# A change to a kernel

A Trainium2 kernel in Tile for eight cores. Each change is traced through the code before it is run; then its result is given, and at the end why.

## The inputs

From the reference program:

~~~python
D_MODEL = 1024
BATCH = 1
SEQ = 256
DEPTH = 1
CHUNK = 64
MEM_LEN = 256
CONV_DIM = D_MODEL
CONV_WIDTH = 3
SB_HEADS = 16
SB_HEAD_DIM = 64
SB_DIM = SB_HEADS * SB_HEAD_DIM
SB_BLOCK = 128
X_HEADS = 4
X_HEAD_DIM = 256
X_DIM = X_HEADS * X_HEAD_DIM
N_BRANCH = 3
D_FF = 4 * D_MODEL
EPS = 1e-6
IN_SPLITS = [CONV_DIM, CONV_DIM, CONV_DIM, SB_DIM, SB_DIM, SB_DIM, X_DIM, N_BRANCH * D_MODEL]
IN_COLS = int(sum(IN_SPLITS))
DEPTH_2 = 2
FOX_HEADS = 8
FOX_HEAD_DIM = 64
FOX_WIDTH = FOX_HEADS * FOX_HEAD_DIM
RET_HEADS = 4
RET_HEAD_DIM = 128
RET_WIDTH = RET_HEADS * RET_HEAD_DIM
MIX_WIDTH = FOX_WIDTH + RET_WIDTH
IN_COLS_2 = 3 * FOX_WIDTH + FOX_HEADS + 4 * RET_WIDTH
D_FF_2 = 4 * D_MODEL
Q_BLOCK = 128
RET_CHUNK = 128
ROPE_BASE = 10000.0
LN_EPS = 1e-5
GN_EPS = 1e-5
DEEPNORM_ALPHA = (2 * DEPTH_2) ** 0.25
DEEPNORM_BETA = (8 * DEPTH_2) ** -0.25
_drawn_inputs = setup_float32
def setup_float32(seed=0):
    out = dict(first_inputs(seed))
    for name, value in second_inputs(seed + 1).items():
        if name != "x":
            out[name + "_2"] = value
    return out
def setup_float32(seed=0):
    import zlib
    import numpy as np
    out = dict(_drawn_inputs(seed))
    spreads = {}
    factors = {'g_mix': 2.689,
     'g_mem': 8.0,
     'q_norm_g': 8.0,
     'k_norm_g': 8.0,
     'g_mlp': 3.034,
     'ret_gn_g_2': 8.0}
    for name, (base, spread) in spreads.items():
        noise = np.random.default_rng([zlib.crc32(name.encode()), seed]).standard_normal(out[name].shape)
        drawn = base * np.exp(spread * noise) if base else spread * noise
        out[name] = __import__('jax').numpy.asarray(drawn.astype(out[name].dtype))
    for name, factor in factors.items():
        out[name] = (out[name] * factor).astype(out[name].dtype)
    return out
def setup_inputs():
    return {k: jnp.asarray(v).astype(jnp.bfloat16) for k, v in setup_float32(0).items()}
~~~

## The kernel

This version passes the check below. Parts that the changes do not touch are left out, as marked.

~~~python
import numpy as np
from concourse import mybir
import concourse.bass as bass
A8 = ("core_a", "core_b", "hbm")
BF = mybir.dt.bfloat16
HF = mybir.dt.float16
F32 = mybir.dt.float32
ACT = mybir.ActivationFunctionType
OP = mybir.AluOpType
AX = mybir.AxisListType
ALPHA = (2 * 2) ** 0.25
def input_shard_spec():
    col = (None, None, A8)
    return {
        "w_conv_out": col, "w_sb_out": col, "w_x_out": col, "w_out": col,
        "w_up": col, "w_down": (None, A8, None),
        "w_out_2": col, "w_ff1_2": col, "w_ff2_2": (None, A8, None),
        "conv_w": col, "g_mlp": (None, A8), "b_forget_2": (None, A8),
        "ret_gn_g_2": (None, ("core_a", "core_b"), "hbm"),
    }
def _consts():
    i = np.arange(128)
    s, t = i[:, None], i[None, :]
    ident = (s == t).astype(np.float32)
    mask01 = (s < t).astype(np.float32)
    tri = -(s >= t).astype(np.float32)
    nones = -np.ones((128, 128), np.float32)
    perm = np.zeros((128, 128), np.float32)
    for m in range(64):
        perm[m + 64, m] = -1.0
        perm[m, m + 64] = 1.0
    half = 64
    inv = 10000.0 ** (-np.arange(half, dtype=np.float32) / half)
    ang = np.arange(256, dtype=np.float32)[:, None] * inv[None, :]
    cos = np.concatenate([np.cos(ang).T, np.cos(ang).T], 0)
    sin = np.concatenate([np.sin(ang).T, np.sin(ang).T], 0)
    ch = np.concatenate([ident, -nones, mask01, tri, nones, perm], 1)
    cr = np.concatenate([cos, sin], 1)
    foxneg = np.where(t > s, -1e30, 0.0)
    sbneg = np.where(s >= t, -1e30, 0.0)
    cbb = np.concatenate([ident, foxneg, sbneg], 1)
    cf = np.concatenate([(s <= t).astype(np.float32), np.ones((128, 128))], 1).astype(np.float32)
    dec = np.zeros((4, 128, 384), np.float32)
    for h in range(4):
        lg = np.log(1.0 - 2.0 ** (-5.0 - h))
        d0 = (t - s).astype(np.float64)
        d1 = d0 + 128
        b0 = np.where(d0 >= 0, np.exp(lg * np.maximum(d0, 0)), 0.0)
        b1 = np.exp(lg * d1)
        dec[h] = np.concatenate([b0, b1, b0], 1) * (128 ** -0.5)
    return ch, cr, cbb, cf, dec
def kernel(tc, ins, outs):
    import ml_dtypes
    nc = tc.nc
    out = outs[0]
    G = [list(range(8))]
    ch_np, cr_np, cbb_np, cf_np, dec_np = _consts()
    ch_d = nc.inline_tensor(ch_np.astype(np.float16), name="chf")
    cr_d = nc.inline_tensor(cr_np.astype(np.float16), name="crf")
    cbb_d = nc.inline_tensor(cbb_np.astype(ml_dtypes.bfloat16), name="cbf")
# ... lines 61 to 64 left out
    with es:
# ... lines 66 to 71 left out
        pm = es.enter_context(tc.tile_pool(name="pm", bufs=4, space=bass.MemoryType.PSUM))
        pa = es.enter_context(tc.tile_pool(name="pa", bufs=4, space=bass.MemoryType.PSUM))
        def W(name, shape, dt=BF, tag=None):
            return wp.tile(shape, dt, name=name, tag=tag or name)
        def T(name, shape, dt=F32, bufs=None, tag=None):
            if tag is None:
                if dt == F32 and list(shape) == [128, 256]:
                    tag, bufs = "f256", 8
                elif dt == F32 and shape[-1] in (384, 512) or list(shape) == [128, 2, 256] and dt == F32:
                    tag, bufs = "f512", 4
                elif shape[-1] <= 2:
                    bufs = bufs or 2
                else:
                    bufs = min(bufs or 2, 2)
            return tp.tile(shape, dt, name=name, tag=tag or name, **({"bufs": bufs} if bufs else {}))
        cnt = [0]
        def PM(shape, dt=F32):
            cnt[0] += 1
            return pm.tile(shape, dt, name="pm%d" % cnt[0], tag="mm")
        def PA(shape, dt=F32):
            cnt[0] += 1
            return pa.tile(shape, dt, name="pa%d" % cnt[0], tag="acc")
        def R(name, shape, dt=HF, tag=None):
            return ap_.tile(shape, dt, name=name, tag=tag or name)
        V, S, P, gp, sy = nc.vector, nc.scalar, nc.tensor, nc.gpsimd, nc.sync
        Uag = [R("uag%d" % i, [128, 8, 256]) for i in range(3)]
        Mag = R("mag", [128, 8, 256])
        X1ag = R("x1ag", [128, 8, 256])
        Sag = [R("sag%d" % i, [9, 512], F32) for i in range(3)]
        Sag = Sag + Sag[1:]
        PAg = R("pag", [128, 8, 256], BF)
        X2ag = [Uag[2], Uag[0]]
# ... lines 104 to 106 left out
        odd = pid % 2
        vec1 = W("vec1", [64, 128])
        vec2 = W("vec2", [32, 128])
        V.memset(vec1[:], 0.0)
        V.memset(vec2[:], 0.0)
        xt = T("xt", [128, 2, 1024], BF, bufs=4, tag="b4")
        xv = ins["x"][0].rearrange("(a p) n -> p a n", p=128)
        cbb = W("cbb", [128, 384])
        S.dma_start(out=xt[:, 0, :], in_=xv[:, 0, :])
        gp.dma_start(out=vec1[0:8, :], in_=ins["g_mix"][0].rearrange("(k p) -> k p", p=128))
        S.dma_start(out=cbb[:, 0:128], in_=cbb_d[:, 0:128])
        S.dma_start(out=xt[:, 1, :], in_=xv[:, 1, :])
        S.dma_start(out=cbb[:, 128:384], in_=cbb_d[:, 128:384])
        cb = W("cb", [128, 768], HF)
        gp.dma_start(out=cb[:], in_=ch_d[:, :])
        ident_b, foxneg, sbneg = cbb[:, 0:128], cbb[:, 128:256], cbb[:, 256:384]
        ident, ones_h, mask01, tri, nones, perm = [cb[:, i * 128:(i + 1) * 128] for i in range(6)]
        rows = {"g_mix": (0, 0)}
        nr = [8, 0]
        def vrow(name, ap, n, grp, w=128, eng=gp):
            vec = (vec1, vec2)[grp]
            eng.dma_start(out=vec[nr[grp]:nr[grp] + n, 0:w], in_=ap)
            rows[name] = (grp, nr[grp])
            nr[grp] += n
        vrow("g_mem", ins["g_mem"][0].rearrange("(k p) -> k p", p=128), 8, 0)
        vrow("qn", ins["q_norm_g"][0].rearrange("(k p) -> k p", p=128), 2, 0)
        vrow("kn", ins["k_norm_g"][0].rearrange("(k p) -> k p", p=128), 2, 0)
        vrow("conv_w", ins["conv_w"][0], 3, 0)
        vrow("g_mlp", ins["g_mlp"][:, :], 1, 0)
        w_in = ins["w_in"][0]
        def wsl(name, src, c0, n, eng=sy):
            t = W(name, [128, 8, n], tag={"w_sq": "s2a", "w_sk": "s2b", "w_sv": "s3", "w_ch": "s2c"}.get(name))
            eng.dma_start(out=t[:], in_=src[:, bass.ds(c0, n)].rearrange("(k p) n -> p k n", p=128))
            return t
# ... lines 141 to 145 left out
        sy.dma_start(out=mt[:], in_=mv_)
# ... lines 147 to 154 left out
        sy.dma_start(out=xl[:], in_=ins["x"][0][:, bass.ds(pid * 128, 128)].rearrange("(a p) n -> p a n", p=128))
        def wout(name, src, tag=None):
            t = W(name, [128, 8, 128], tag=tag)
            sy.dma_start(out=t[:], in_=src.rearrange("(p j) n -> p j n", p=128))
            return t
        def gate(t):
            gp.memset(t[0:1, 0, 0:1], 0.0)
        def wup(name, src, tag):
            t = W(name, [128, 8, 512], tag=tag)
            gate(t)
            for h in range(2):
                sy.dma_start(out=t[:, :, h * 256:(h + 1) * 256], in_=src[:, h * 256:(h + 1) * 256].rearrange("(p j) n -> p j n", p=128))
            return t
        def wdown(name, src, tag):
            t = W(name, [128, 4, 1024], tag=tag)
            gate(t)
            for h in range(2):
                sy.dma_start(out=t[:, :, h * 512:(h + 1) * 512], in_=src[:, h * 512:(h + 1) * 512].rearrange("(k p) n -> p k n", p=128))
            return t
        w_yo = {}
        for i in (1, 2, 0):
            w_yo[i] = wout("w_yo%d" % i, ins[("w_conv_out", "w_sb_out", "w_x_out")[i]][0])
        w_o = wout("w_o", ins["w_out"][0])
        for nm in ("ln1_g_2", "ln1_b_2", "ln2_g_2", "ln2_b_2"):
            vrow(nm, ins[nm][:, bass.ds(pid * 128, 128)], 2, 1, eng=sy)
        gbr = W("gbr", [1, 256])
        sy.dma_start(out=gbr[:, 0:128], in_=ins["ln2_g_2"][1:2, bass.ds(pid * 128, 128)])
        sy.dma_start(out=gbr[:, 128:256], in_=ins["ln2_b_2"][1:2, bass.ds(pid * 128, 128)])
# ... lines 183 to 194 left out
        d2 = [{}, {}]
        def pj(t, l, c0, n):
            sy.dma_start(out=t, in_=ins["w_in_2"][l][:, bass.ds(c0, n)].rearrange("(p j) n -> p j n", p=128))
        def load_ret(l):
            d = d2[l]
            d["rk"] = W("rk%d" % l, [128, 8, 128], tag="s2c" if l else "w_cc")
            gate(d["rk"])
            pj(d["rk"][:], l, 2056 + hd * 128, 128)
            d["rq"] = W("rq%d" % l, [128, 8, 128], tag="s2b" if l else "w_cb")
            gate(d["rq"])
            pj(d["rq"][:], l, 1544 + hd * 128, 128)
        def load_tok(l):
            d = d2[l]
            t = d["tok"] = W("tok%d" % l, [128, 8, 257], tag="s3" if l else "w_k")
            gate(t)
            pj(t[:, :, 0:64], l, 1024 + pid * 64, 64)
            pj(t[:, :, 64:128], l, 2568 + hd * 128 + (1 - odd) * 64, 64)
            pj(t[:, :, 128:192], l, 2568 + hd * 128 + odd * 64, 64)
            pj(t[:, :, 192:256], l, 3080 + pid * 64, 64)
            pj(t[:, :, 256:257], l, 1536 + pid, 1)
        def load_fqk(l):
            d = d2[l]
            d["fqk"] = W("fqk%d" % l, [128, 8, 128], tag="s2a" if l else "w_g0")
            gate(d["fqk"])
            pj(d["fqk"][:, :, 0:64], l, pid * 64, 64)
            pj(d["fqk"][:, :, 64:128], l, 512 + pid * 64, 64)
        def load_mlp(l):
            d = d2[l]
            t = d["o"] = W("wo2_%d" % l, [128, 8, 128], tag="w_g2" if l else "w_g1")
            gate(t)
            sy.dma_start(out=t[:], in_=ins["w_out_2"][l].rearrange("(p j) n -> p j n", p=128))
            d["f1"] = wup("wf1_%d" % l, ins["w_ff1_2"][l], "wup_a" if l else "wup_b")
            d["f2"] = wdown("wf2_%d" % l, ins["w_ff2_2"][l], "wdn_a" if l else "wdn_b")
        onesb = W("onesb", [128, 1])
        V.memset(onesb[:], 1.0)
        ones9 = W("ones9", [9, 128], F32)
        V.memset(ones9[:], 1.0)
        eps5 = W("eps5", [128, 1], F32)
        V.memset(eps5[:], 1e-5)
        zero = W("zero", [128, 1], F32)
        V.memset(zero[:], 0.0)
        one = W("one", [128, 1], F32)
        V.memset(one[:], 1.0)
        mhalf = W("mhalf", [128, 2], F32)
        V.memset(mhalf[:], -0.5)
        one11 = W("one11", [1, 128])
        V.memset(one11[:], 1.0)
# ... lines 242 to 248 left out
        fkA = W("fkA", [97, 256], HF)
        def act(o, i, f, bias=None, scale=1.0, **kw):
            S.activation(o, i, f, bias=bias if bias is not None else zero[0:i.shape[0], :], scale=scale, **kw)
        def copyS(o, i, scale=1.0):
            S.activation(o, i, ACT.Copy, scale=scale)
        def mm(o, l, r, start, stop):
            P.matmul(o, l, r, start=start, stop=stop, skip_group_check=True)
        def preload():
            w_ = T("pre", [128, 1], F32, bufs=1)
            act(w_[:], one[:], ACT.Exp)
        vt1 = W("vt1", [128, 64], F32)
        vt2 = W("vt2", [128, 32], F32)
        def vcol(name, k=0):
            g, c = rows[name]
            return (vt1, vt2)[g][:, c + k:c + k + 1]
        for i, e in enumerate((1e-6, 1e-5, 1e-5)):
            gp.memset(Sag[i][:, 0:256], 0.0)
            gp.memset(Sag[i][:, 256:512], e)
        gp.memset(z2[:], 0.0)
        gp.memset(zt[:], 0.0)
        gp.memset(fqA[:], 0.0)
        gp.memset(fqA[64:65, :], 16.0)
        gp.memset(fqA[96:97, :], 16.0)
        cc = es.enter_context(tc.collective(
            replica_groups=G, shared_outs=[t[:] for t in Uag + [Mag, X1ag, PAg]] + [t[0:8, :] for t in Sag[:3]], sems=30))
        semi = [0]
        def bcast(sends, acq, after=None):
            s = cc.sems[semi[0]]
            semi[0] += 1
            tot = 0
            for o, i, pat in sends:
                tot += cc.remote_dma_broadcast_einops(o, i, remote_sem=s, **pat)
            if after:
                after()
            cc.wait_inc(s, tot, acquire=[a for a in acq])
        AGP = dict(repeat="R (a b) f -> S (R a) b f", sizes={"b": 8})
        def ag(dst, src, after=None):
            bcast([(dst, src, AGP)], [dst], after)
        def keep_warm(t, n):
            ps = PM([128, 256])
            for _ in range(n):
                mm(ps[:], ident, t, True, True)
        def diag_bc(col2):
            ps = PM([128, 256])
            for a in range(2):
                dg = T("dg", [128, 128], HF, bufs=4, tag="dg")
                V.tensor_scalar(dg[:], ident, col2[:, a:a + 1], None, OP.mult)
                mm(ps[:, a * 128:(a + 1) * 128], ones_h, dg[:], True, True)
            return ps
        def proj(w, x, n0=0, n=128, po=0, ps=None, stop=True):
            ps = PM([128, 256]) if ps is None else ps
            for k in range(8):
                mm(ps[po:po + n, 0:256] if len(ps.shape) == 2 else ps, w[:, k, n0:n0 + n], x[:, k, :], k == 0, stop and k == 7)
            return ps
        def transpose_in(tok, gname, name, engs):
            xg = T(name, [128, 8, 256], HF, bufs=4, tag="b4")
            for kk in range(2):
# ... lines 306 to 339 left out
        def sb_z(ps, hp, first, last):
            mm(ps[:, 0:256], kT[hp, 0:128], qT[hp, :], first, last)
            mm(ps[:, 256:384], kT[hp, 128:256], qT[hp, 128:256], False, last)
# ... lines 343 to 439 left out
        rq = T("rqx", [128, 2], F32, bufs=1)
# ... lines 441 to 443 left out
        ch = T("ch", [128, 256], F32, bufs=1)
# ... lines 445 to 459 left out
        pbs, nbs, sms = [], [], []
# ... lines 461 to 500 left out
        ag(Uag[2][:], oX[:])
        uC = R("uC", [128, 256])
        V.tensor_tensor(uC[:], cb_ps[:], y[:], OP.mult)
        hold = {}
        def up1():
            hold["w_up"] = wup("w_up", ins["w_up"][0], "wup_a")
        ag(Uag[0][:], uC[:], up1)
        gt = R("gt", [128, 3, 256], F32)
        for i in range(3):
# ... lines 510 to 532 left out
        def gate3(t):
            gp.memset(t[0:1, 0:1], 0.0)
# ... lines 535 to 546 left out
        def dn1():
            hold["w_dn"] = wdown("w_dn", ins["w_down"][0], "wdn_a")
# ... lines 549 to 551 left out
        def stats_send(xgs, xf, ln, dst, after=None):
            xs = T("xs", [128, 2, 256], BF, bufs=2)
            act(xs[:, 1, :], xf, ACT.Square)
            if ln:
                V.tensor_copy(xs[:, 0, :], xf)
            else:
                gp.memset(xs[:, 0, :], 0.0)
            st_ps = PM([1, 512])
            mm(st_ps[:], mean1[:], xs[:].rearrange("p a f -> p (a f)"), True, True)
            st = T("st", [1, 512], F32, bufs=1)
            copyS(st[:], st_ps[:])
            sg = Sag[sidx[0]]
            sidx[0] += 1
            sends = [(sg[0:8, :], st[:], dict(repeat="R p f -> S (R p) f"))]
            if dst is not None:
                sends = [(dst[:], xgs, AGP)] + sends
            bcast(sends, ([dst[:]] if dst is not None else []) + [sg[0:8, :]], after)
            return sg
        def ln_a(sg, mean=True):
            m_ps = PM([128, 2, 2])
            for q in range(0 if mean else 1, 2):
                for a in range(2):
                    P.matmul(m_ps[:, q, a:a + 1], sg[:, q * 256 + a * 128:q * 256 + (a + 1) * 128], ones9[:, 0:1], start=True, stop=True)
            if not mean:
                r1 = T("r1", [128, 2], F32, bufs=1)
                V.reciprocal(r1[:], m_ps[:, 1, :])
                return r1
            nmu = T("tnm", [128, 2], F32)
            V.tensor_scalar(nmu[:], m_ps[:, 0, :], -1.0, None, OP.mult)
            v = T("tvar", [128, 2], F32)
            V.tensor_tensor(v[:], nmu[:], nmu[:], OP.mult)
            V.scalar_tensor_tensor(v[:], m_ps[:, 1, :], 1.0, v[:], OP.mult, OP.subtract)
            rs = T("trs", [128, 2], F32)
            gp.tensor_tensor(rs[:], v[:], mhalf[:], OP.pow)
            return nmu, v, rs
        def ln_b(st):
            nmu, v, rs = st
            V.tensor_copy(zt[:, :, 0], nmu[:])
            V.tensor_tensor(zt[:, :, 32], v[:], rs[:], OP.mult)
            z_ps = PM([33, 256], HF)
            for a in range(2):
                P.transpose(z_ps[:, a * 128:(a + 1) * 128], zt[:, a, :], ident)
            ms = T("ms", [33, 256], HF, bufs=2)
            V.tensor_copy(ms[:], z_ps[:])
            return ms
        def ln_c(st, sg):
            r_ps = diag_bc(st[2])
            rstd = T("rstd", [128, 256], F32)
            copyS(rstd[:], r_ps[:])
            u_ps = PM([128, 256])
            P.matmul(u_ps[:], ones9[:], sg[:, 0:256], start=True, stop=True)
            mu = T("mu", [128, 256], F32)
            copyS(mu[:], u_ps[:])
            return mu, rstd
        def colsum(z, w, n, name):
            ps = PM([33, n])
            for j in range(8):
                mm(ps[:], z[:, j, :], w[:, j, 0:n], j == 0, j == 7)
            t = T(name, [33, n], HF, bufs=1)
            V.tensor_copy(t[:], ps[:])
            return t
        def mlp(xag, w1, w2_, cs, sg, wait_fn, after=None):
            hid = T("hid", [128, 4, 256], BF, bufs=1)
            ups = [PM([128, 2, 256]) for _ in range(2)]
            st = ms = None
            def up(m):
                for j in range(8):
                    mm(ups[m // 2][:, m % 2, :], w1[:, j, m * 128:(m + 1) * 128], xag[:, j, :], j == 0 and m % 2 == 0, j == 7 and cs is None)
            def evac(i):
                rl = T("rl", [128, 2, 256], F32)
                act(rl[:], ups[i][:], ACT.Relu)
                V.tensor_tensor(hid[:, 2 * i:2 * i + 2, :], rl[:], rl[:], OP.mult)
            def corr(m):
                mm(ups[m // 2][:, m % 2, :], cs[:, m * 128:(m + 1) * 128], ms[:], False, True)
            up(0)
            if cs is not None:
                st = ln_a(sg)
            up(1)
            if cs is None:
                evac(0)
                st = ln_a(sg, False)
            up(2)
            if cs is not None:
                ms = ln_b(st)
            up(3)
            if cs is not None:
                for m in range(4):
                    corr(m)
                    if m == 1:
                        evac(0)
            evac(1)
            part = T("part", [128, 8, 256], BF, bufs=4, tag="b4")
            accs = [PA([128, 2, 256]) for _ in range(4)]
            for n in range(8):
                for k in range(2):
                    mm(accs[n % 4][:, n // 4, :], w2_[:, k, n * 128:(n + 1) * 128], hid[:, k, :], k == 0 and n < 4, False)
            for n in range(8):
                for k in range(2, 4):
                    mm(accs[n % 4][:, n // 4, :], w2_[:, k, n * 128:(n + 1) * 128], hid[:, k, :], False, k == 3)
                if n % 2:
                    V.tensor_copy(part[:, n, :], accs[n % 4][:, n // 4, :])
                else:
                    copyS(part[:, n, :], accs[n % 4][:, n // 4, :])
            bcast([(PAg[:], part[:], dict(rearrange="R p S f -> S p R f"))], [PAg[:]], after)
            wait_fn(st)
            ps = PM([128, 256])
            for r in range(8):
                mm(ps[:], ident_b, PAg[:, r, :], r == 0, r == 7)
            return ps
        ps = PM([128, 256])
        for j in range(8):
            mm(ps[:], w_o[:, j, :], Mag[:, j, :], j == 0, j == 7)
        xgs = T("xgs", [128, 256], HF)
        V.scalar_tensor_tensor(xgs[:], ps[:], gh[:], x0g[:], OP.mult, OP.add)
        x1 = R("x1", [128, 256], F32)
        V.scalar_tensor_tensor(x1[:], ps[:], 0.5, x0[:], OP.mult, OP.add)
        def l0a():
            load_ret(0)
            load_tok(0)
        sg = stats_send(xgs[:], x1[:], False, X1ag, l0a)
        keep_warm(xgs[:], 8)
        bfb = W("bfb", [128, 2], F32)
        gnt = W("gnt", [128, 2], F32)
        gbt = [W("gb1_0", [128, 8, 33]), W("gb1_1", [128, 8, 33]), W("gb2_0", [128, 8, 33])]
        GB = {}
        def setup_late():
# ... lines 678 to 697 left out
            V.tensor_scalar(gnt[:], gn_ps[:], 0.5, None, OP.mult)
        def ga_col(nm, l):
            i = ("ln1_g_2", "ln1_b_2", "ln2_g_2", "ln2_b_2").index(nm)
            return GB["a"][:, 2 * i + l:2 * i + l + 1]
        r2m = R("r2m", [128, 256], F32)
        def wait0(r1):
            r_ps = diag_bc(r1)
            copyS(r2m[:], r_ps[:])
            setup_late()
            keep_warm(hold["x"], 6)
        late = {}
        def l0b():
            load_fqk(0)
            late["c"] = late_consts()
        hold["x"] = xgs[:]
        ps = mlp(X1ag, hold["w_up"], hold["w_dn"], None, sg, wait0, l0b)
        crt, cf, dec = late["c"]
        cosT, sinT = crt[:, 0:256], crt[:, 256:512]
        triu, ones_f = cf[:, 0:128], cf[:, 128:256]
        t = T("t", [128, 256], F32)
        V.tensor_tensor(t[:], ps[:], r2m[:], OP.mult)
        x2b = R("x2b", [128, 256])
        V.tensor_tensor(x2b[:], t[:], x1[:], OP.add)
        x2 = R("x2", [128, 256], F32)
        V.tensor_tensor(x2[:], t[:], x1[:], OP.add)
        ag(X2ag[0][:], x2b[:], lambda: load_mlp(0))
        keep_warm(x2b[:], 10)
        aY = R("aY", [128, 256], F32)
        aYg = R("aYg", [128, 256], F32)
        xin = X2ag[0]
        sgn = None
        css = None
        for l in range(2):
# ... lines 731 to 737 left out
                if norm and a == 0:
                    lst = ln_a(sgn)
            rtk = lst[2] if norm else None
            kq_ps = PM([128, 2, 256])
            for i, nm in ((1, "rk"), (0, "rq")):
                for j in range(8):
                    mm(kq_ps[:, i, :], d[nm][:, j, :], xin[:, j, :], j == 0 and i == 1, j == 7 and not norm)
# ... lines 745 to 751 left out
            for a in range(2):
                V.scalar_tensor_tensor(fl[:, a:a + 1], tk_ps[a][:, 256:257], rtk[:, a:a + 1] if norm else 1.0, bfb[:, l:l + 1], OP.mult, OP.add)
            fa = T("fa", [128, 2], F32)
            act(fa[:], fl[:], ACT.Abs)
            act(fa[:], fa[:], ACT.Exp, scale=-1.0)
            qk = T("rqk", [128, 2, 256], HF, bufs=1)
            copyS(qk[:], kq_ps[:])
            act(fa[:], fa[:], ACT.Ln, bias=one[:])
            preload()
            fqk_ps = PM([128, 256])
            for j in range(8):
# ... lines 763 to 809 left out
            mm(ro_ps[:, 1, :], inn[:, 256:384], tv[:, 1, 64:192], False, True)
            copyS(fkA[64:97, :], z_ps[64:97, :])
            if norm:
                mu, rstd = ln_c(lst, sgn)
                V.scalar_tensor_tensor(fqA[0:64, :], fqk_ps[0:64, :], 0.125, rstd[0:64, :], OP.mult, OP.mult)
                V.tensor_tensor(fkA[0:64, :], fqk_ps[64:128, :], rstd[64:128, :], OP.mult)
            else:
# ... lines 817 to 822 left out
                mm(s_ps[:, 0:n], fqA[:, a * 128:(a + 1) * 128], fkA[:, 0:n], True, False)
                mm(s_ps[:, a * 128:n], ident_b, foxneg, False, True)
                fss.append(s_ps)
            cs1 = colsum(gbt[l], d["f1"], 512, "cs1")
            bst = T("gbst", [128, 2, 6], F32, bufs=1)
            gmv = T("gmv", [128, 2, 2], F32, bufs=1)
            for a in range(2):
                V.bn_stats(bst[:, a, :], ro_ps[:, a, :])
                V.bn_aggr(gmv[:, a, :], bst[:, a, :])
            gs = T("gs", [128, 2], F32)
            if norm:
                V.tensor_tensor(gs[:], gmv[:, :, 1], rtk[:], OP.mult)
                V.tensor_tensor(gs[:], gs[:], rtk[:], OP.mult)
                V.tensor_scalar(gs[:], gs[:], 1e-5, None, OP.add)
            else:
                V.tensor_scalar(gs[:], gmv[:, :, 1], 1e-5, None, OP.add)
            gp.tensor_tensor(gs[:], gs[:], mhalf[:], OP.pow)
            if norm:
                gp.tensor_tensor(gs[:], gs[:], rtk[:], OP.mult)
            sgt = T("sgt", [128, 2, 64], F32, bufs=1)
            act(sgt[:], rgt[:], ACT.Tanh, scale=0.5)
            V.scalar_tensor_tensor(sgt[:], sgt[:], 1.0, rgt[:], OP.add, OP.mult)
            yv = T("yv", [128, 2, 64], F32, bufs=1)
            for a in range(2):
                V.scalar_tensor_tensor(yv[:, a, :], ro_ps[:, a, 64:128], gmv[:, a, 0:1], sgt[:, a, :], OP.subtract, OP.mult)
            mix = T("mix", [128, 256], HF, bufs=2)
            mr_ps = PA([128, 256], HF)
            yh = T("yh", [128, 2, 64], HF, bufs=1)
            for a in range(2):
                V.tensor_scalar(yh[:, a, :], yv[:, a, :], gs[:, a:a + 1], None, OP.mult)
                P.transpose(mr_ps[64:128, a * 128:(a + 1) * 128], yh[:, a, :], ident)
            S.activation(mix[64:128, :], mr_ps[64:128, :], ACT.Copy, scale=gnt[64:128, l:l + 1])
            for a in range(2):
                n = (a + 1) * 128
                nb = T("fnb", [128, 1], F32, bufs=2)
                V.tensor_reduce(nb[:], fss[a][:, 0:n], AX.X, OP.max, negate=True)
                p = T("fp", [128, 256], HF, bufs=2)
                sm = T("fsm", [128, 1], F32, bufs=2)
                act(p[:, 0:n], fss[a][:, 0:n], ACT.Exp, bias=nb[:], accum_out=sm[:])
                V.reciprocal(sm[:], sm[:])
                V.tensor_scalar(p[:, 0:n], p[:, 0:n], sm[:], None, OP.mult)
                fps.append(p)
            fpt_ps = PM([128, 384], HF)
            P.transpose(fpt_ps[:, 0:128], fps[0][:, 0:128], ident)
            P.transpose(fpt_ps[:, 128:256], fps[1][:, 0:128], ident)
            P.transpose(fpt_ps[:, 256:384], fps[1][:, 128:256], ident)
            fpT = T("fpT", [128, 384], HF, bufs=1)
            V.tensor_copy(fpT[:], fpt_ps[:])
            fo_ps = PM([64, 256])
            mm(fo_ps[:], tv[:, 0, 0:64], fpT[:, 0:256], True, False)
            mm(fo_ps[:, 128:256], tv[:, 1, 0:64], fpT[:, 256:384], False, True)
            V.tensor_copy(mix[0:64, :], fo_ps[:])
            MX = Mag
            bcast([(MX[64:128], mix[64:128, :], AGP), (MX[0:64], mix[0:64, :], AGP)], [MX[:]])
            if norm:
                V.tensor_tensor(aY[:], xr2[:], mu[:], OP.subtract)
                V.tensor_tensor(aY[:], aY[:], rstd[:], OP.mult)
                V.tensor_scalar(aY[:], aY[:], ga_col("ln2_g_2", 0), ga_col("ln2_b_2", 0), OP.mult, OP.add)
            else:
                V.tensor_scalar(aY[:], x2[:], ALPHA, None, OP.mult)
            V.tensor_scalar(aYg[:], aY[:], vcol("ln1_g_2", l), None, OP.mult)
            keep_warm(mix[:], 8)
            ps = PM([128, 256])
            for j in range(8):
                mm(ps[:], d["o"][:, j, :], MX[:, j, :], j == 0, j == 7)
            xgs = T("xgs", [128, 256], HF)
            V.scalar_tensor_tensor(xgs[:], ps[:], vcol("ln1_g_2", l), aYg[:], OP.mult, OP.add)
            xr = R("xr1_%d" % l, [128, 256], F32, tag="xr1")
            V.tensor_tensor(xr[:], ps[:], aY[:], OP.add)
            def nxt():
                if l == 0:
                    load_ret(1)
                    load_tok(1)
            sg = stats_send(xgs[:], xr[:], True, X1ag, nxt)
            keep_warm(xgs[:], 8)
            y1 = T("y1", [128, 256], F32)
            y1g = T("y1g", [128, 256], F32)
            rs2 = T("rs2", [128, 256], F32)
            lst_m = {}
            def wait1(st):
                mu, rstd = ln_c(st, sg)
                V.tensor_tensor(y1[:], xr[:], mu[:], OP.subtract)
                V.tensor_tensor(y1[:], y1[:], rstd[:], OP.mult)
                act(rs2[:], rstd[:], ACT.Square)
                V.tensor_scalar(y1[:], y1[:], ga_col("ln1_g_2", l), ga_col("ln1_b_2", l), OP.mult, OP.add)
                V.tensor_scalar(y1g[:], y1[:], vcol("ln2_g_2", l), None, OP.mult)
                if l == 0:
                    lst_m["css"] = {nm: colsum(gbt[2], d2[1][nm], n, "cs" + nm) for nm, n in (("rq", 128), ("rk", 128), ("tok", 257))}
                else:
                    keep_warm(xgs[:], 6)
            ps = mlp(X1ag, d["f1"], d["f2"], cs1, sg, wait1, (lambda: load_fqk(1)) if l == 0 else None)
            css = lst_m.get("css")
            t = T("t", [128, 256], F32)
            V.tensor_tensor(t[:], ps[:], rs2[:], OP.mult)
            xgs = T("xgs", [128, 256], HF)
            V.scalar_tensor_tensor(xgs[:], t[:], vcol("ln2_g_2", l), y1g[:], OP.mult, OP.add)
            xr2 = R("xr2_%d" % l, [128, 256], F32, tag="xr2")
            V.tensor_tensor(xr2[:], t[:], y1[:], OP.add)
            if l == 0:
                sgn = stats_send(xgs[:], xr2[:], True, X2ag[1], lambda: load_mlp(1))
                css["fqk"] = colsum(gbt[2], d2[1]["fqk"], 128, "csfqk")
                keep_warm(xgs[:], 6)
                xin = X2ag[1]
            else:
# ... lines 927 to 942 left out
~~~

## The check

Each version is built for the chip and then run in the instruction-level simulator with its race detector on. The run must end, and the outputs must be finite and agree with the reference within bounds. A version can fail by a data race, a semaphore race, a deadlock, NaN or inf, wrong values, a read of memory that it has not written, or a refusal by the build. The simulator fills memory that was never written with NaN and refuses most reads of bytes that still belong to an earlier tile. Tile gives a tile its slot at its first write; tiles of one tag take their slots in the order in which the code first writes them, while other ready work may be reordered; a deadlock over slots is found when the kernel is built.

## Change 1, to the kernel above

~~~diff
--- before.py
+++ after.py
@@ -40,6 +40,11 @@
     sbneg = np.where(s >= t, -1e30, 0.0)
     cbb = np.concatenate([ident, foxneg, sbneg], 1)
     cf = np.concatenate([(s <= t).astype(np.float32), np.ones((128, 128))], 1).astype(np.float32)
+    sel = np.zeros((17, 130), np.float32)
+    sel[0:16:2, 0] = 1.0
+    sel[1:17:2, 1] = 1.0
+    sel[16, 1] = 1.0
+    sel[0:16:2, 2:130] = 1.0
     dec = np.zeros((4, 128, 384), np.float32)
     for h in range(4):
         lg = np.log(1.0 - 2.0 ** (-5.0 - h))
@@ -48,13 +53,14 @@
         b0 = np.where(d0 >= 0, np.exp(lg * np.maximum(d0, 0)), 0.0)
         b1 = np.exp(lg * d1)
         dec[h] = np.concatenate([b0, b1, b0], 1) * (128 ** -0.5)
-    return ch, cr, cbb, cf, dec
+    return ch, cr, cbb, cf, dec, sel
 def kernel(tc, ins, outs):
     import ml_dtypes
     nc = tc.nc
     out = outs[0]
     G = [list(range(8))]
-    ch_np, cr_np, cbb_np, cf_np, dec_np = _consts()
+    ch_np, cr_np, cbb_np, cf_np, dec_np, sel_np = _consts()
+    sel_d = nc.inline_tensor(sel_np, name="csel")
     ch_d = nc.inline_tensor(ch_np.astype(np.float16), name="chf")
     cr_d = nc.inline_tensor(cr_np.astype(np.float16), name="crf")
     cbb_d = nc.inline_tensor(cbb_np.astype(ml_dtypes.bfloat16), name="cbf")
@@ -97,7 +103,7 @@
         Uag = [R("uag%d" % i, [128, 8, 256]) for i in range(3)]
         Mag = R("mag", [128, 8, 256])
         X1ag = R("x1ag", [128, 8, 256])
-        Sag = [R("sag%d" % i, [9, 512], F32) for i in range(3)]
+        Sag = [R("sag%d" % i, [17, 256], F32) for i in range(3)]
         Sag = Sag + Sag[1:]
         PAg = R("pag", [128, 8, 256], BF)
         X2ag = [Uag[2], Uag[0]]
@@ -107,6 +113,7 @@
         odd = pid % 2
         vec1 = W("vec1", [64, 128])
         vec2 = W("vec2", [32, 128])
+        sel = W("sel", [17, 130], F32)
         V.memset(vec1[:], 0.0)
         V.memset(vec2[:], 0.0)
         xt = T("xt", [128, 2, 1024], BF, bufs=4, tag="b4")
@@ -133,6 +140,7 @@
         vrow("kn", ins["k_norm_g"][0].rearrange("(k p) -> k p", p=128), 2, 0)
         vrow("conv_w", ins["conv_w"][0], 3, 0)
         vrow("g_mlp", ins["g_mlp"][:, :], 1, 0)
+        gp.dma_start(out=sel[:], in_=sel_d[:, :])
         w_in = ins["w_in"][0]
         def wsl(name, src, c0, n, eng=sy):
             t = W(name, [128, 8, n], tag={"w_sq": "s2a", "w_sk": "s2b", "w_sv": "s3", "w_ch": "s2c"}.get(name))
@@ -175,6 +183,10 @@
         for i in (1, 2, 0):
             w_yo[i] = wout("w_yo%d" % i, ins[("w_conv_out", "w_sb_out", "w_x_out")[i]][0])
         w_o = wout("w_o", ins["w_out"][0])
+        w_up = W("w_up", [128, 8, 512], tag="wup_a")
+        def load_up(h):
+            sy.dma_start(out=w_up[:, :, h * 256:(h + 1) * 256], in_=ins["w_up"][0][:, h * 256:(h + 1) * 256].rearrange("(p j) n -> p j n", p=128))
+        load_up(0)
         for nm in ("ln1_g_2", "ln1_b_2", "ln2_g_2", "ln2_b_2"):
             vrow(nm, ins[nm][:, bass.ds(pid * 128, 128)], 2, 1, eng=sy)
         gbr = W("gbr", [1, 256])
@@ -227,14 +239,14 @@
             d["f2"] = wdown("wf2_%d" % l, ins["w_ff2_2"][l], "wdn_a" if l else "wdn_b")
         onesb = W("onesb", [128, 1])
         V.memset(onesb[:], 1.0)
-        ones9 = W("ones9", [9, 128], F32)
-        V.memset(ones9[:], 1.0)
         eps5 = W("eps5", [128, 1], F32)
         V.memset(eps5[:], 1e-5)
         zero = W("zero", [128, 1], F32)
         V.memset(zero[:], 0.0)
         one = W("one", [128, 1], F32)
         V.memset(one[:], 1.0)
+        ecst = W("ecst", [128, 2], F32)
+        V.memset(ecst[:], float(np.float32(np.e)))
         mhalf = W("mhalf", [128, 2], F32)
         V.memset(mhalf[:], -0.5)
         one11 = W("one11", [1, 128])
@@ -262,15 +274,14 @@
             g, c = rows[name]
             return (vt1, vt2)[g][:, c + k:c + k + 1]
         for i, e in enumerate((1e-6, 1e-5, 1e-5)):
-            gp.memset(Sag[i][:, 0:256], 0.0)
-            gp.memset(Sag[i][:, 256:512], e)
+            gp.memset(Sag[i][:], e)
         gp.memset(z2[:], 0.0)
         gp.memset(zt[:], 0.0)
         gp.memset(fqA[:], 0.0)
         gp.memset(fqA[64:65, :], 16.0)
         gp.memset(fqA[96:97, :], 16.0)
         cc = es.enter_context(tc.collective(
-            replica_groups=G, shared_outs=[t[:] for t in Uag + [Mag, X1ag, PAg]] + [t[0:8, :] for t in Sag[:3]], sems=30))
+            replica_groups=G, shared_outs=[t[:] for t in Uag + [Mag, X1ag, PAg]] + [t[0:16, :] for t in Sag[:3]], sems=30))
         semi = [0]
         def bcast(sends, acq, after=None):
             s = cc.sems[semi[0]]
@@ -501,9 +512,10 @@
         ag(Uag[2][:], oX[:])
         uC = R("uC", [128, 256])
         V.tensor_tensor(uC[:], cb_ps[:], y[:], OP.mult)
-        hold = {}
+        hold = {"w_up": w_up}
         def up1():
-            hold["w_up"] = wup("w_up", ins["w_up"][0], "wup_a")
+            gp.memset(w_up[0:1, 0, 256:257], 0.0)
+            load_up(1)
         ag(Uag[0][:], uC[:], up1)
         gt = R("gt", [128, 3, 256], F32)
         for i in range(3):
@@ -556,31 +568,33 @@
                 V.tensor_copy(xs[:, 0, :], xf)
             else:
                 gp.memset(xs[:, 0, :], 0.0)
+            if dst is not None:
+                keep_warm(xgs, 3)
             st_ps = PM([1, 512])
             mm(st_ps[:], mean1[:], xs[:].rearrange("p a f -> p (a f)"), True, True)
             st = T("st", [1, 512], F32, bufs=1)
             copyS(st[:], st_ps[:])
             sg = Sag[sidx[0]]
             sidx[0] += 1
-            sends = [(sg[0:8, :], st[:], dict(repeat="R p f -> S (R p) f"))]
+            sends = [(sg[0:16, :], st[:], dict(repeat="R p (q f) -> S (R q p) f", sizes={"q": 2}))]
             if dst is not None:
                 sends = [(dst[:], xgs, AGP)] + sends
-            bcast(sends, ([dst[:]] if dst is not None else []) + [sg[0:8, :]], after)
+            bcast(sends, ([dst[:]] if dst is not None else []) + [sg[0:16, :]], after)
             return sg
         def ln_a(sg, mean=True):
             m_ps = PM([128, 2, 2])
-            for q in range(0 if mean else 1, 2):
-                for a in range(2):
-                    P.matmul(m_ps[:, q, a:a + 1], sg[:, q * 256 + a * 128:q * 256 + (a + 1) * 128], ones9[:, 0:1], start=True, stop=True)
+            for a in range(2):
+                P.matmul(m_ps[:, a, :], sg[:, a * 128:(a + 1) * 128], sel[:, 0:2], start=True, stop=True)
             if not mean:
                 r1 = T("r1", [128, 2], F32, bufs=1)
-                V.reciprocal(r1[:], m_ps[:, 1, :])
-                return r1
+                V.tensor_copy(r1[:], m_ps[:, :, 1])
+                gp.tensor_tensor(r1[:], r1[:], mhalf[:], OP.pow)
+                return None, None, r1
             nmu = T("tnm", [128, 2], F32)
-            V.tensor_scalar(nmu[:], m_ps[:, 0, :], -1.0, None, OP.mult)
+            V.tensor_scalar(nmu[:], m_ps[:, :, 0], -1.0, None, OP.mult)
             v = T("tvar", [128, 2], F32)
             V.tensor_tensor(v[:], nmu[:], nmu[:], OP.mult)
-            V.scalar_tensor_tensor(v[:], m_ps[:, 1, :], 1.0, v[:], OP.mult, OP.subtract)
+            V.scalar_tensor_tensor(v[:], m_ps[:, :, 1], 1.0, v[:], OP.mult, OP.subtract)
             rs = T("trs", [128, 2], F32)
             gp.tensor_tensor(rs[:], v[:], mhalf[:], OP.pow)
             return nmu, v, rs
@@ -594,15 +608,17 @@
             ms = T("ms", [33, 256], HF, bufs=2)
             V.tensor_copy(ms[:], z_ps[:])
             return ms
-        def ln_c(st, sg):
+        def bc_rstd(st):
             r_ps = diag_bc(st[2])
             rstd = T("rstd", [128, 256], F32)
             copyS(rstd[:], r_ps[:])
+            return rstd
+        def bc_mu(sg):
             u_ps = PM([128, 256])
-            P.matmul(u_ps[:], ones9[:], sg[:, 0:256], start=True, stop=True)
+            P.matmul(u_ps[:], sel[:, 2:130], sg[:], start=True, stop=True)
             mu = T("mu", [128, 256], F32)
             copyS(mu[:], u_ps[:])
-            return mu, rstd
+            return mu
         def colsum(z, w, n, name):
             ps = PM([33, n])
             for j in range(8):
@@ -614,31 +630,32 @@
             hid = T("hid", [128, 4, 256], BF, bufs=1)
             ups = [PM([128, 2, 256]) for _ in range(2)]
             st = ms = None
-            def up(m):
-                for j in range(8):
+            def up(m, js=range(8)):
+                for j in js:
                     mm(ups[m // 2][:, m % 2, :], w1[:, j, m * 128:(m + 1) * 128], xag[:, j, :], j == 0 and m % 2 == 0, j == 7 and cs is None)
+            def corr(m):
+                mm(ups[m // 2][:, m % 2, :], cs[:, m * 128:(m + 1) * 128], ms[:], False, True)
             def evac(i):
                 rl = T("rl", [128, 2, 256], F32)
-                act(rl[:], ups[i][:], ACT.Relu)
-                V.tensor_tensor(hid[:, 2 * i:2 * i + 2, :], rl[:], rl[:], OP.mult)
-            def corr(m):
-                mm(ups[m // 2][:, m % 2, :], cs[:, m * 128:(m + 1) * 128], ms[:], False, True)
+                for q in range(2):
+                    V.scalar_tensor_tensor(rl[:, q, :], ups[i][:, q, :], 0.0, rstd[:], OP.max, OP.mult)
+                act(hid[:, 2 * i:2 * i + 2, :], rl[:], ACT.Square)
             up(0)
-            if cs is not None:
-                st = ln_a(sg)
+            st = ln_a(sg, cs is not None)
             up(1)
-            if cs is None:
-                evac(0)
-                st = ln_a(sg, False)
             up(2)
             if cs is not None:
                 ms = ln_b(st)
-            up(3)
+            rstd = bc_rstd(st)
+            up(3, range(4))
             if cs is not None:
-                for m in range(4):
-                    corr(m)
-                    if m == 1:
-                        evac(0)
+                corr(0)
+                corr(1)
+            evac(0)
+            up(3, range(4, 8))
+            if cs is not None:
+                corr(2)
+                corr(3)
             evac(1)
             part = T("part", [128, 8, 256], BF, bufs=4, tag="b4")
             accs = [PA([128, 2, 256]) for _ in range(4)]
@@ -653,7 +670,7 @@
                 else:
                     copyS(part[:, n, :], accs[n % 4][:, n // 4, :])
             bcast([(PAg[:], part[:], dict(rearrange="R p S f -> S p R f"))], [PAg[:]], after)
-            wait_fn(st)
+            wait_fn(rstd)
             ps = PM([128, 256])
             for r in range(8):
                 mm(ps[:], ident_b, PAg[:, r, :], r == 0, r == 7)
@@ -669,7 +686,7 @@
             load_ret(0)
             load_tok(0)
         sg = stats_send(xgs[:], x1[:], False, X1ag, l0a)
-        keep_warm(xgs[:], 8)
+        keep_warm(xgs[:], 3)
         bfb = W("bfb", [128, 2], F32)
         gnt = W("gnt", [128, 2], F32)
         gbt = [W("gb1_0", [128, 8, 33]), W("gb1_1", [128, 8, 33]), W("gb2_0", [128, 8, 33])]
@@ -699,11 +716,10 @@
         def ga_col(nm, l):
             i = ("ln1_g_2", "ln1_b_2", "ln2_g_2", "ln2_b_2").index(nm)
             return GB["a"][:, 2 * i + l:2 * i + l + 1]
-        r2m = R("r2m", [128, 256], F32)
         def wait0(r1):
-            r_ps = diag_bc(r1)
-            copyS(r2m[:], r_ps[:])
             setup_late()
+            w_ = T("lnw", [128, 1], F32, bufs=1)
+            act(w_[:], one[:], ACT.Ln)
             keep_warm(hold["x"], 6)
         late = {}
         def l0b():
@@ -714,14 +730,15 @@
         crt, cf, dec = late["c"]
         cosT, sinT = crt[:, 0:256], crt[:, 256:512]
         triu, ones_f = cf[:, 0:128], cf[:, 128:256]
-        t = T("t", [128, 256], F32)
-        V.tensor_tensor(t[:], ps[:], r2m[:], OP.mult)
         x2b = R("x2b", [128, 256])
-        V.tensor_tensor(x2b[:], t[:], x1[:], OP.add)
+        V.tensor_tensor(x2b[:], ps[:], x1[:], OP.add)
         x2 = R("x2", [128, 256], F32)
-        V.tensor_tensor(x2[:], t[:], x1[:], OP.add)
-        ag(X2ag[0][:], x2b[:], lambda: load_mlp(0))
-        keep_warm(x2b[:], 10)
+        V.tensor_tensor(x2[:], ps[:], x1[:], OP.add)
+        def l0c():
+            load_mlp(0)
+            load_ret(1)
+        ag(X2ag[0][:], x2b[:], l0c)
+        keep_warm(x2b[:], 12)
         aY = R("aY", [128, 256], F32)
         aYg = R("aYg", [128, 256], F32)
         xin = X2ag[0]
@@ -738,6 +755,9 @@
                 if norm and a == 0:
                     lst = ln_a(sgn)
             rtk = lst[2] if norm else None
+            rtk2 = T("rtk2", [128, 2], F32)
+            if norm:
+                gp.tensor_tensor(rtk2[:], rtk[:], rtk[:], OP.mult)
             kq_ps = PM([128, 2, 256])
             for i, nm in ((1, "rk"), (0, "rq")):
                 for j in range(8):
@@ -752,11 +772,11 @@
             for a in range(2):
                 V.scalar_tensor_tensor(fl[:, a:a + 1], tk_ps[a][:, 256:257], rtk[:, a:a + 1] if norm else 1.0, bfb[:, l:l + 1], OP.mult, OP.add)
             fa = T("fa", [128, 2], F32)
-            act(fa[:], fl[:], ACT.Abs)
-            act(fa[:], fa[:], ACT.Exp, scale=-1.0)
+            V.scalar_tensor_tensor(fa[:], fl[:], -1.0, fl[:], OP.mult, OP.min)
+            gp.tensor_tensor(fa[:], ecst[:], fa[:], OP.pow)
             qk = T("rqk", [128, 2, 256], HF, bufs=1)
+            act(fa[:], fa[:], ACT.Ln, bias=one[:])
             copyS(qk[:], kq_ps[:])
-            act(fa[:], fa[:], ACT.Ln, bias=one[:])
             preload()
             fqk_ps = PM([128, 256])
             for j in range(8):
@@ -810,7 +830,8 @@
             mm(ro_ps[:, 1, :], inn[:, 256:384], tv[:, 1, 64:192], False, True)
             copyS(fkA[64:97, :], z_ps[64:97, :])
             if norm:
-                mu, rstd = ln_c(lst, sgn)
+                rstd = bc_rstd(lst)
+                mu = bc_mu(sgn)
                 V.scalar_tensor_tensor(fqA[0:64, :], fqk_ps[0:64, :], 0.125, rstd[0:64, :], OP.mult, OP.mult)
                 V.tensor_tensor(fkA[0:64, :], fqk_ps[64:128, :], rstd[64:128, :], OP.mult)
             else:
@@ -823,57 +844,75 @@
                 mm(s_ps[:, 0:n], fqA[:, a * 128:(a + 1) * 128], fkA[:, 0:n], True, False)
                 mm(s_ps[:, a * 128:n], ident_b, foxneg, False, True)
                 fss.append(s_ps)
-            cs1 = colsum(gbt[l], d["f1"], 512, "cs1")
+            cs_ps = PM([33, 512])
+            def cs_part(js):
+                for j in js:
+                    mm(cs_ps[:], gbt[l][:, j, :], d["f1"][:, j, :], j == 0, j == 7)
+            cs_part(range(3))
             bst = T("gbst", [128, 2, 6], F32, bufs=1)
             gmv = T("gmv", [128, 2, 2], F32, bufs=1)
+            gs = T("gs", [128, 2], F32)
+            sgt = T("sgt", [128, 2, 64], F32, bufs=1)
+            yv = T("yv", [128, 2, 64], F32, bufs=1)
+            yh = T("yh", [128, 2, 64], HF, bufs=1)
+            mix = T("mix", [128, 256], HF, bufs=2)
+            sms, fps = {}, {}
+            def fmax(a):
+                nb = T("fnb", [128, 1], F32, bufs=2)
+                V.tensor_reduce(nb[:], fss[a][:, 0:(a + 1) * 128], AX.X, OP.max, negate=True)
+                p = T("fp", [128, 256], HF, bufs=2)
+                sm = T("fsm", [128, 1], F32, bufs=2)
+                act(p[:, 0:(a + 1) * 128], fss[a][:, 0:(a + 1) * 128], ACT.Exp, bias=nb[:], accum_out=sm[:])
+                sms[a], fps[a] = sm, p
+            def fscale(a):
+                n = (a + 1) * 128
+                V.reciprocal(sms[a][:], sms[a][:])
+                V.tensor_scalar(fps[a][:, 0:n], fps[a][:, 0:n], sms[a][:], None, OP.mult)
+            act(sgt[:], rgt[:], ACT.Tanh, scale=0.5)
             for a in range(2):
                 V.bn_stats(bst[:, a, :], ro_ps[:, a, :])
+            for a in range(2):
                 V.bn_aggr(gmv[:, a, :], bst[:, a, :])
-            gs = T("gs", [128, 2], F32)
             if norm:
-                V.tensor_tensor(gs[:], gmv[:, :, 1], rtk[:], OP.mult)
-                V.tensor_tensor(gs[:], gs[:], rtk[:], OP.mult)
+                V.tensor_tensor(gs[:], gmv[:, :, 1], rtk2[:], OP.mult)
                 V.tensor_scalar(gs[:], gs[:], 1e-5, None, OP.add)
             else:
                 V.tensor_scalar(gs[:], gmv[:, :, 1], 1e-5, None, OP.add)
             gp.tensor_tensor(gs[:], gs[:], mhalf[:], OP.pow)
             if norm:
                 gp.tensor_tensor(gs[:], gs[:], rtk[:], OP.mult)
-            sgt = T("sgt", [128, 2, 64], F32, bufs=1)
-            act(sgt[:], rgt[:], ACT.Tanh, scale=0.5)
+            fmax(1)
             V.scalar_tensor_tensor(sgt[:], sgt[:], 1.0, rgt[:], OP.add, OP.mult)
-            yv = T("yv", [128, 2, 64], F32, bufs=1)
             for a in range(2):
                 V.scalar_tensor_tensor(yv[:, a, :], ro_ps[:, a, 64:128], gmv[:, a, 0:1], sgt[:, a, :], OP.subtract, OP.mult)
-            mix = T("mix", [128, 256], HF, bufs=2)
+            fmax(0)
+            for a in range(2):
+                V.tensor_scalar(yh[:, a, :], yv[:, a, :], gs[:, a:a + 1], None, OP.mult)
+            fscale(1)
             mr_ps = PA([128, 256], HF)
-            yh = T("yh", [128, 2, 64], HF, bufs=1)
-            for a in range(2):
-                V.tensor_scalar(yh[:, a, :], yv[:, a, :], gs[:, a:a + 1], None, OP.mult)
+            for a in range(2):
                 P.transpose(mr_ps[64:128, a * 128:(a + 1) * 128], yh[:, a, :], ident)
             S.activation(mix[64:128, :], mr_ps[64:128, :], ACT.Copy, scale=gnt[64:128, l:l + 1])
-            for a in range(2):
-                n = (a + 1) * 128
-                nb = T("fnb", [128, 1], F32, bufs=2)
-                V.tensor_reduce(nb[:], fss[a][:, 0:n], AX.X, OP.max, negate=True)
-                p = T("fp", [128, 256], HF, bufs=2)
-                sm = T("fsm", [128, 1], F32, bufs=2)
-                act(p[:, 0:n], fss[a][:, 0:n], ACT.Exp, bias=nb[:], accum_out=sm[:])
-                V.reciprocal(sm[:], sm[:])
-                V.tensor_scalar(p[:, 0:n], p[:, 0:n], sm[:], None, OP.mult)
-                fps.append(p)
+            fscale(0)
             fpt_ps = PM([128, 384], HF)
-            P.transpose(fpt_ps[:, 0:128], fps[0][:, 0:128], ident)
             P.transpose(fpt_ps[:, 128:256], fps[1][:, 0:128], ident)
             P.transpose(fpt_ps[:, 256:384], fps[1][:, 128:256], ident)
+            P.transpose(fpt_ps[:, 0:128], fps[0][:, 0:128], ident)
             fpT = T("fpT", [128, 384], HF, bufs=1)
             V.tensor_copy(fpT[:], fpt_ps[:])
             fo_ps = PM([64, 256])
             mm(fo_ps[:], tv[:, 0, 0:64], fpT[:, 0:256], True, False)
             mm(fo_ps[:, 128:256], tv[:, 1, 0:64], fpT[:, 256:384], False, True)
             V.tensor_copy(mix[0:64, :], fo_ps[:])
+            cs_part(range(3, 8))
+            cs1 = T("cs1", [33, 512], HF, bufs=1)
+            V.tensor_copy(cs1[:], cs_ps[:])
             MX = Mag
-            bcast([(MX[64:128], mix[64:128, :], AGP), (MX[0:64], mix[0:64, :], AGP)], [MX[:]])
+            def tok1():
+                if l == 0:
+                    load_tok(1)
+                    load_fqk(1)
+            bcast([(MX[64:128], mix[64:128, :], AGP), (MX[0:64], mix[0:64, :], AGP)], [MX[:]], tok1)
             if norm:
                 V.tensor_tensor(aY[:], xr2[:], mu[:], OP.subtract)
                 V.tensor_tensor(aY[:], aY[:], rstd[:], OP.mult)
@@ -881,7 +920,7 @@
             else:
                 V.tensor_scalar(aY[:], x2[:], ALPHA, None, OP.mult)
             V.tensor_scalar(aYg[:], aY[:], vcol("ln1_g_2", l), None, OP.mult)
-            keep_warm(mix[:], 8)
+            keep_warm(mix[:], 4)
             ps = PM([128, 256])
             for j in range(8):
                 mm(ps[:], d["o"][:, j, :], MX[:, j, :], j == 0, j == 7)
@@ -890,37 +929,33 @@
             xr = R("xr1_%d" % l, [128, 256], F32, tag="xr1")
             V.tensor_tensor(xr[:], ps[:], aY[:], OP.add)
             def nxt():
-                if l == 0:
-                    load_ret(1)
-                    load_tok(1)
+                pass
             sg = stats_send(xgs[:], xr[:], True, X1ag, nxt)
-            keep_warm(xgs[:], 8)
+            if l == 0:
+                css = {nm: colsum(gbt[2], d2[1][nm], n, "cs" + nm) for nm, n in (("tok", 257), ("fqk", 128))}
+            else:
+                keep_warm(xgs[:], 6)
             y1 = T("y1", [128, 256], F32)
             y1g = T("y1g", [128, 256], F32)
-            rs2 = T("rs2", [128, 256], F32)
-            lst_m = {}
-            def wait1(st):
-                mu, rstd = ln_c(st, sg)
+            def wait1(rstd):
+                mu = bc_mu(sg)
                 V.tensor_tensor(y1[:], xr[:], mu[:], OP.subtract)
                 V.tensor_tensor(y1[:], y1[:], rstd[:], OP.mult)
-                act(rs2[:], rstd[:], ACT.Square)
                 V.tensor_scalar(y1[:], y1[:], ga_col("ln1_g_2", l), ga_col("ln1_b_2", l), OP.mult, OP.add)
                 V.tensor_scalar(y1g[:], y1[:], vcol("ln2_g_2", l), None, OP.mult)
+                w_ = T("lnw", [128, 1], F32, bufs=1)
+                act(w_[:], one[:], ACT.Ln)
                 if l == 0:
-                    lst_m["css"] = {nm: colsum(gbt[2], d2[1][nm], n, "cs" + nm) for nm, n in (("rq", 128), ("rk", 128), ("tok", 257))}
+                    css.update({nm: colsum(gbt[2], d2[1][nm], n, "cs" + nm) for nm, n in (("rq", 128), ("rk", 128))})
                 else:
                     keep_warm(xgs[:], 6)
-            ps = mlp(X1ag, d["f1"], d["f2"], cs1, sg, wait1, (lambda: load_fqk(1)) if l == 0 else None)
-            css = lst_m.get("css")
-            t = T("t", [128, 256], F32)
-            V.tensor_tensor(t[:], ps[:], rs2[:], OP.mult)
+            ps = mlp(X1ag, d["f1"], d["f2"], cs1, sg, wait1)
             xgs = T("xgs", [128, 256], HF)
-            V.scalar_tensor_tensor(xgs[:], t[:], vcol("ln2_g_2", l), y1g[:], OP.mult, OP.add)
+            V.scalar_tensor_tensor(xgs[:], ps[:], vcol("ln2_g_2", l), y1g[:], OP.mult, OP.add)
             xr2 = R("xr2_%d" % l, [128, 256], F32, tag="xr2")
-            V.tensor_tensor(xr2[:], t[:], y1[:], OP.add)
+            V.tensor_tensor(xr2[:], ps[:], y1[:], OP.add)
             if l == 0:
                 sgn = stats_send(xgs[:], xr2[:], True, X2ag[1], lambda: load_mlp(1))
-                css["fqk"] = colsum(gbt[2], d2[1]["fqk"], 128, "csfqk")
                 keep_warm(xgs[:], 6)
                 xin = X2ag[1]
             else:
~~~

### Trace

1. Hunks in order.
 - `_consts`: new `sel` [17,130].
 - `kernel` top: unpack, `sel_d` fp32.
 - `Sag` [9,512] becomes [17,256].
 - `sel` tile and its gp DMA.
 - `w_up` (tag wup_a) allocated early; `load_up(0)` on sy, half 1 in `up1`.
 - `ones9` removed, `ecst` [128,2] added.
 - Sag memsets and shared_outs.
 - `stats_send`: warm matmuls, new row pattern.
 - `ln_a`, `bc_rstd`, `bc_mu` replace the old statistics matmuls and `ln_c`.
 - `mlp`: rstd applied before the square; `corr`/`evac` reordered.
 - `r2m` and `rs2` removed; Ln preload tile `lnw`.
 - `load_ret(1)`, `load_tok(1)`, `load_fqk(1)` moved earlier.
 - `rtk2`; Abs/Exp replaced by min and pow.
 - Retention/forget tail reordered; `cs_ps` split in two; `css` split in two.

2. Selector rows. The pattern `"R p (q f) -> S (R q p) f"` with q=2, p=1 puts rank R's mean half on row 2R and its square half on row 2R+1. Rank 0: rows 0,1; rank 4: 8,9; rank 7: 14,15. `sel[0:16:2, 0]` marks 0,2,…,14; `sel[1:17:2, 1]` marks 1,…,15; `sel[16, 1]` adds row 16. `gp.memset(Sag[i][:], e)` leaves e on row 16, which no broadcast touches (`sg[0:16, :]`). Column 0 gives the mean, column 1 mean square plus eps; columns 2:130 give the mean on every partition. These equal the old sums.

3. Could the row send mis-address, since the Trainium skill warns that a later DMA dim stepping partitions stays in one partition's row? For one sender R is fixed and p is 1, so the destination is q rows of f with q leading; the source keeps partition 0 and steps q by 256 elements in its row. Neither side needs a partition step in a later dim as printed. How the helper orders its dims is not visible; the shapes 8·2·1 = 16 by 256 agree with `sg[0:16, :]`.

4. `ln_a` matmuls: lhsT `sg[:, a*128:(a+1)*128]` is [17,128], rhs `sel[:, 0:2]` [17,2], output [128,2] at `m_ps[:, a, :]`, all fp32 from partition 0. The a=1 start clears the bank's bits, not data; nothing accumulates afterwards, so a=0 survives. Readers use `m_ps[:, :, 0]` and `[:, :, 1]`, matching the [a,q] layout. `bc_mu`: [17,128] against [17,256] gives [128,256]. `sel` is filled by gp DMA before any use, fp32 to fp32.

5. Is reuse of sag1 and sag2 still ordered across cores? Sequence: sag0, sag1, sag2, sag1, sag2. The late reader of sag1 in layer 0 is `bc_mu(sg)` in `wait1`; it feeds y1, then xr2 and the `sgn` broadcast. Every core needs that data before its layer 1 send into sag1. For sag2, `bc_mu(sgn)` feeds aY, then the X1ag send, which precedes the final send. Both write-after-read chains hold.

6. MLP arithmetic. Old: relu(u)², with the product scaled later by 1/(ms+eps) or rstd². New: `OP.max` with 0, times rstd, then Square. rstd is positive and per token along the free dim, so it commutes with the contraction over features; the removed `t` multiplications match. For `cs is None`, `r1` is now pow −0.5 instead of the reciprocal, and `return None, None, r1` fits `st[2]` in `bc_rstd`. The vector instruction has one PSUM input (`ups`) and one SBUF input, which the Trainium skill's PSUM page allows.

7. MLP accumulation. Bank of ups[0]: start at m=0, j=0 only; m=1 overwrites clear columns. Bank of ups[1]: start at m=2, j=0; m=3 runs j 0..3, then 4..7, no second start. corr(0), corr(1) precede evac(0); corr(2), corr(3) follow all of up(3) and precede evac(1). Each evac sees complete sums. `rstd` is bound before the first `evac` call.

8. PM slots in `mlp` (4, tag mm), first-write order: ups0, m_ps, ups1, z_ps, r_ps. The fifth, r_ps, needs m_ps released; its readers (nmu, v) need nothing later. With `cs is None` there are four. No cycle. Tag f256 (8 slots): rstd, mu, y1, y1g coexist in `wait1`, fewer than before since rs2 and t are gone.

9. Does `cs_ps`, held open across the tail, starve PM? Suppose the left-out allocation puts fss[0], fss[1] and even ro_ps in PM: with cs_ps that makes four. fpt_ps then needs one released: ro_ps by the yv operations, fss by the two Exp activations, none of which waits on fpt_ps. fo_ps follows equally. The j loop starts at 0 and resumes at 3 in its own bank, so the interleaved transposes, in other banks, clear nothing of it. `cs1` is copied after j=7.

10. Tail order. `fmax(1)`, `fmax(0)` fill `sms`, `fps` before `fscale`; p slots are 2 and both are live, no third. `fps` as dict indexes by 0 and 1 as the transposes do. `fpT` is copied after three transposes into disjoint ranges. `gs` for norm uses var·rtk², with `rtk2` written by gp under `if norm`, and read only there. Unwritten in layer 0, it has no read there.

11. Forget gate. `scalar_tensor_tensor(fa, fl, -1.0, fl, mult, min)` is min(−f, f) = −|f|. `ecst` holds e on 128×2, so pow gives exp(−|f|); Ln with bias one follows. All operands are SBUF fp32, so GpSimd touches no PSUM. Finite: base positive, result in (0,1].

12. Weight slots. `load_up(0)` writes columns 0:256 and the gating memset touches 256:257 only, which `load_up(1)` then overwrites; the whole tile is written before `mlp`. The next printed tenant of wup_a, wf1_1, comes in `load_mlp(1)`, after layer 0's MLP. Whether a left-out line uses wup_a earlier cannot be seen. rk1/rq1 (s2c, s2b) and tok1/fqk1 (s3, s2a) follow w_ch, w_sk, w_sv, w_sq, printed in the tag map; per-tag order is unchanged.

13. Does `css` still have its data? `tok` and `fqk` are loaded in `tok1` at the Mag broadcast, before their colsums; `rq`, `rk` in `l0c`. gbt[2] is prepared in `setup_late` (partly left out), run in wait0, earlier still. `css.update` runs in layer 0's `wait1` after `css` is bound. All four keys exist by layer 1, and `load_mlp(1)` does not touch their tags.

14. Removed names: printed uses of `ones9`, `ln_c`, `r2m`, `rs2`, `lst_m` are all gone; left-out lines (including 927–942) cannot be searched. Space: each Sag shrinks by 1 KiB per partition, r2m goes, sel replaces ones9 at 8 bytes more; net smaller.

15. Weighing: no fault on the printed lines. The riskiest new access is the 16-row remote write into `Sag` with its selector read, closed by `sel[0:16:2, 0]` and `sel[1:17:2, 1]` matching rows (R q). Second is `cs_ps` held across the tail, closed by the independent release of the fss banks. The forecast is that the version passes, with residual doubt over unseen tag tenants and the helper's dim order.

Verdict before the run: it passes the check (chance of passing: 82 in 100).

### Result

The version passed the check.

## Why change 1 passed

A near version read memory that it had not written, or went out of bounds:

~~~text
concourse.bass_interp.WorkerFailure: Worker process crashed during simulation: 1 (exit code 1), 2 (exit code 1), 3 (exit code 1), 4 (exit code 1), 5 (exit code 1), 6 (exit code 1), 7 (exit code 1), 8 (exit code 1)
Worker 1 raised RuntimeError: Attempt to read data for sbuf tensor fp_1069 (id: 178) accessed memory that's partially uninitialized
(The other workers' errors are in this exception's `raised`, and on stderr.)
~~~

From that version to this one:

~~~diff
--- before.py
+++ after.py
@@ -857,5 +857,5 @@
             yh = T("yh", [128, 2, 64], HF, bufs=1)
             mix = T("mix", [128, 256], HF, bufs=2)
-            nbs, sms, fps = [], [], []
+            sms, fps = {}, {}
             def fmax(a):
                 nb = T("fnb", [128, 1], F32, bufs=2)
@@ -864,6 +864,5 @@
                 sm = T("fsm", [128, 1], F32, bufs=2)
                 act(p[:, 0:(a + 1) * 128], fss[a][:, 0:(a + 1) * 128], ACT.Exp, bias=nb[:], accum_out=sm[:])
-                sms.append(sm)
-                fps.append(p)
+                sms[a], fps[a] = sm, p
             def fscale(a):
                 n = (a + 1) * 128
~~~

The place that could most easily have broken is the softmax bookkeeping, because the change calls `fmax(1)` before `fmax(0)`. The line that keeps it right is `sms[a], fps[a] = sm, p` with `sms, fps = {}, {}`: each tile is stored under its block index whatever the call order.

In the near version `sms.append(sm)` and `fps.append(p)` put block 1's tiles at position 0 and block 0's at position 1. Block 0's `p` is written only in columns 0:128, since `act(p[:, 0:(a + 1) * 128], ...)` has a = 0. `fscale(1)` then takes `fps[1]`, that tile, and reads `fps[a][:, 0:n]` with n = 256, so columns 128:256 were never written. The message says a read of `fp_1069` "accessed memory that's partially uninitialized", which fits. It names the tile, not the instruction; `fscale(1)` is the likely reader, as the first consumer after both calls, before `P.transpose(fpt_ps[:, 256:384], fps[1][:, 128:256], ident)`.

The rule is the checker's, from the message: a read such as the one in `fscale(1)` must touch only written bytes. The index mismatch itself comes from the code. In the kernel before the change, `for a in range(2)` appended in index order, so lists were safe there.

On a chip. No chip run of this version is shown, and a pass in the simulator leaves that open.

The trace in hindsight. Step 10 decided it: `fmax(1)`, `fmax(0)` fill `sms`, `fps` before `fscale`, and "`fps` as dict indexes by 0 and 1 as the transposes do". It closed the real risk, though it did not say that the reversed call order is what makes the dict necessary, and the last step ranked other places as riskiest.



Step 9 rested on a supposed placement of `fss` and `ro_ps`; steps 12 and 14 on left-out lines for tag tenants and removed names; step 13 on `setup_late`, partly left out. Step 3 left the helper's order of dims open. The pass settles these doubts for the checker: no slot deadlock, no missing name, no wrong values.

To carry over. When a reorder calls a helper out of index order, check that its results are stored by index rather than by append, and that each later read stays within the columns written for that index.
